# A change to a kernel

A Trainium2 kernel in raw Bass. Each change is traced through the code before it is run; then its result is given, and at the end why.

## The inputs

From the reference program:

~~~python
D_MODEL = 2048
BATCH = 1
SEQ = 256
DEPTH = 1
ATTN_WIDTH = D_MODEL // 2
HEAD_DIM = 64
N_Q_HEADS = ATTN_WIDTH // HEAD_DIM
N_KV_HEADS = 2
GROUP = N_Q_HEADS // N_KV_HEADS
KV_WIDTH = N_KV_HEADS * HEAD_DIM
WINDOW = 128
BLOCK = 128
RNN_WIDTH = D_MODEL - ATTN_WIDTH
RNN_HEAD_DIM = 128
N_RNN_HEADS = RNN_WIDTH // RNN_HEAD_DIM
CHUNK = 64
MIX_WIDTH = ATTN_WIDTH + RNN_WIDTH
D_FF = 4 * D_MODEL
IN_WIDTH = ATTN_WIDTH + 2 * KV_WIDTH + 4 * RNN_WIDTH
SPLITS = tuple(int(s) for s in np.cumsum([ATTN_WIDTH, KV_WIDTH, KV_WIDTH,
                                           RNN_WIDTH, RNN_WIDTH, RNN_WIDTH]))
EPS = 1e-6
DEPTH_2 = 2
MIX = D_MODEL
D_MLA = MIX // 2
D_CONV = MIX - D_MLA
N_HEADS = 8
NOPE_DIM = 128
ROPE_DIM = 64
V_DIM = D_MLA // N_HEADS
QK_DIM = NOPE_DIM + ROPE_DIM
Q_LORA = 512
KV_LORA = 256
ROPE_THETA = 10000.0
Q_BLOCK = 128
CONV_K = 31
IN_COLS = Q_LORA + KV_LORA + ROPE_DIM + D_MLA + 2 * D_CONV + D_CONV
_drawn_inputs = setup_inputs
def setup_inputs(seed=0):
    out = dict(first_inputs(seed))
    for name, value in second_inputs(seed + 1).items():
        if name != "x":
            out[name + "_2"] = value
    return out
def setup_inputs(seed=0):
    import zlib
    import numpy as np
    out = dict(_drawn_inputs(seed))
    spreads = {}
    factors = {'rnn_lb_logits': 8.0,
     'ada_b_2': 4.919,
     'norm_g_2': 3.803,
     'q_lat_g_2': 8.0,
     'kv_lat_g_2': 8.0,
     'q_norm_g_2': 8.0,
     'k_norm_g_2': 8.0,
     'glu_b_2': 8.0,
     'dw_b_2': 8.0,
     'conv_ln_g_2': 5.493,
     'conv_ln_b_2': 8.0,
     'b_pw_2': 8.0}
    for name, (base, spread) in spreads.items():
        noise = np.random.default_rng([zlib.crc32(name.encode()), seed]).standard_normal(out[name].shape)
        drawn = base * np.exp(spread * noise) if base else spread * noise
        out[name] = __import__('jax').numpy.asarray(drawn.astype(out[name].dtype))
    for name, factor in factors.items():
        out[name] = (out[name] * factor).astype(out[name].dtype)
    return out
~~~

## The kernel

This version passes the check below. Parts that the changes do not touch are left out, as marked.

~~~python
from contextlib import ExitStack
import numpy as np
import concourse.bass as bass
from concourse import mybir
F32 = mybir.dt.float32
F32R = mybir.dt.float32r
U32 = mybir.dt.uint32
I32 = mybir.dt.int32
ACT = mybir.ActivationFunctionType
ALU = mybir.AluOpType
AX = mybir.AxisListType
EPS = 1e-6
# ... lines 13 to 28 left out
    at, out = 0, {}
# ... lines 30 to 46 left out
def constants():
# ... lines 48 to 53 left out
    rot = np.zeros((128, 128))
# ... lines 55 to 60 left out
    hotr = np.zeros((128, 32))
# ... lines 62 to 67 left out
    causal = np.concatenate([t - p[None, :], t + 128 - p[None, :], t - p[None, :]], 1)
# ... lines 69 to 72 left out
        tt = np.array([b * 2 * m + m + i for b in range(64 // m) for i in range(m)])[None, :]
# ... lines 74 to 77 left out
    at, out = 0, {}
# ... lines 79 to 104 left out
    at = 2 * sum(OUTPUT, ()).index(g)
# ... lines 106 to 108 left out
        self.e, self.signals, self.passed = e, signals, {}
    def wait_ge(self, name, value):
        if self.passed.get(name, 0) < value:
            self.passed[name] = value
            self.e.wait_ge(self.signals[name], value)
def step(nk):
    return max(2, nk // 2)
class Course:
# ... lines 117 to 120 left out
        self.strands, self.half, self.cut, self.opened, self.pace = [], 0, 0, 0, 99
        self.turn, self.held = 0, None
    def small_bank(self):
        self.turn += 1
        if 4 + self.turn % 4 == self.held:
            self.turn += 1
        return 4 + self.turn % 4
# ... lines 128 to 168 left out
        while any(s in self.strands for s in strands):
# ... lines 170 to 173 left out
        self.pair, self.taken, self.before, self.done = pair, taken, before, first + count
        self.staggered, self.onto = staggered, onto
def weight_course(t):
# ... lines 177 to 231 left out
    group, first, stored, taken, before = {}, 0, 0, 0, {}
    for tensor, g, k0, k1, kts, w, pair in order:
# ... lines 234 to 261 left out
        before[pair] = mark
# ... lines 263 to 278 left out
def tiles(nc, ctx):
# ... lines 280 to 295 left out
    sb(ctx, "HS", [128, 256])
# ... lines 297 to 300 left out
    sb(ctx, "ST", [128, 64])
    sb(ctx, "MODC", [128, 2, 3, 16])
    for i in range(8):
        m[f"PS{i}"] = ctx.enter_context(nc.psum_tensor(f"PS{i}", [128, 512], F32))
    sb(ctx, "VT", [128, 4, 256], align=1024)
# ... lines 306 to 328 left out
    sb(ctx, "COS", [128, 256])
    sb(ctx, "SIN", [128, 256])
# ... lines 331 to 339 left out
        sb(c, "KV", [128, 3, 256])
        with ExitStack() as d:
            with ExitStack() as f:
                sb(f, "QN", [128, 8, 256], align=1024)
                sb(f, "QP", [128, 4, 256])
                sb(f, "KN", [128, 8, 256])
                sb(f, "KP", [128, 4, 256])
# ... lines 347 to 352 left out
            sb(d, "R2", [128, 256])
# ... lines 354 to 356 left out
                sb(f, "QLh", [128, 4, 256], F32R)
                sb(f, "QLl", [128, 4, 256], F32R)
            with ExitStack() as f:
                sb(f, "SQR", [128, 4, 256], align=1024)
            with ExitStack() as f:
                sb(f, "S2", [128, 8, 384], align=1024)
# ... lines 363 to 365 left out
def views(m):
    col, place = columns()[0], constant_places()[0]
    def pk(name):
        a, n = col[name]
        return m["PK"][:, a:a + n]
    def cn(name):
        a, n = place[name]
        return m["CN"][:, a:a + n]
    return pk, cn
def bc_tok(v, n):
    return v.rearrange("p (o t) -> p o t", o=1).broadcast_to([128, n, 256])
def flat(v):
    return v.rearrange("p a b -> p (a b)")
PARTS = (slice(0, 128), slice(128, 384))
# ... lines 380 to 382 left out
def tensor_program(e, m, signals, plan):
    chunks, group = plan
    pe = Queue(e, signals)
    pk, cn = views(m)
    ident, ones = cn("ident"), cn("ones")
    bank = [m[f"PS{i}"] for i in range(8)]
    free = {}
    HTh, HTl, Y, VT = m["HTh"], m["HTl"], m["Y"], m["VT"]
# ... lines 391 to 394 left out
    course = Course(chunks, split, adaptive)
    def small():
        b = course.small_bank()
        if b in free:
            pe.wait_ge(*free[b])
        return b
    def mm(b, c0, c1, lhs, rhs, st, sp, rows=slice(0, 128)):
        return e.matmul(bank[b][rows, c0:c1], lhs, rhs, start=st, stop=sp, skip_group_check=True)
# ... lines 403 to 545 left out
    flags = set()
    def attention():
        QA, KA, VA, S = m["QA"], m["KA"], m["VA"], m["S"]
# ... lines 549 to 595 left out
        free[b] = ("att_part", 1)
# ... lines 597 to 601 left out
        free[b] = ("att_root", 1)
        yield
        yield
    def recurrence():
        KK = m["KK"]
        for hh in range(2):
# ... lines 608 to 611 left out
            qr = flat(m["QR"][:, 4 * hh:4 * hh + 4, :])
# ... lines 613 to 642 left out
    def head_outputs():
        HS, SR = m["HS"], m["S"][:, :, 0:256]
        VR = Y[:, 1, :].rearrange("p (t d) -> p t d", t=2)
        for hh in range(2):
            AD = flat(m["FR"][:, 4 * hh:4 * hh + 4, :]).rearrange("p (g t) -> p g t", g=8)
            for n in range(7):
                for i in range(2 * n, 2 * n + 2) if n < 2 else ():
# ... lines 650 to 654 left out
                    pe.wait_ge(*group["w_in", VALUES[hh]].taken)
                    mm(b, 0, 128, v0, AD[:, 2 * i, :], True, True)
                    mm(b, 128, 256, v0, m["AXX"][:, hh, i, :], False, False)
                    mm(b, 128, 256, v1, AD[:, 2 * i + 1, :], False, True).then_inc(signals["r_head"], 1)
                    free[b] = ("r_out", 4 * hh + i + 1)
                if n == 3:
                    b = small()
                    pe.wait_ge("cn", 16)
# ... lines 663 to 669 left out
                if n == 5:
                    pair = [small(), small()]
                    pe.wait_ge("r_ms", hh + 1)
                    for k in range(2):
                        for i, b in enumerate(pair):
                            at = 32 * i
                            op = mm(b, 256 * k, 256 * k + 256, ident[at:at + 32, at + k:at + k + 1].broadcast_to([32, 128]),
                                    HS[at:at + 32, :], k == 0, k == 1)
                            if k:
                                op.then_inc(signals["r_wide"], 1)
                                free[b] = ("r_unit", 2 * hh + i + 1)
                yield
        for hh in range(2):
            while ("late", hh) not in flags:
                yield
    def attention_half():
        while side_a in course.strands or side_r in course.strands:
# ... lines 687 to 693 left out
    def key_latents(L):
        for n in range(6):
            if n == 1:
                b = small()
                pe.wait_ge("l_sq", 2 * L + 1)
                for i in range(2):
                    op = mm(b, 0, 256, ones, VT[:, i, :], i == 0, i == 1)
                op.then_inc(signals["l_ss"], 1)
                free[b] = ("l_root", 2 * L + 1)
            yield
    def query_latents(L):
        for n in range(6):
# ... lines 706 to 760 stand in the diff
        while ("scores", L) not in flags:
            yield
        for n in range(26):
# ... lines 764 to 770 stand in the diff
                    mm(b, 128, 384, qn[:, 128:256], kn, False, False)
                for k, b in enumerate(pair):
                    rows = slice(64 * k, 64 * k + 64)
                    mm(b, 0, 128, QP[rows, i, 0:128], KP[rows, i, 0:128], False, False)
                for k, b in enumerate(pair):
                    rows = slice(64 * k, 64 * k + 64)
                    mm(b, 128, 384, QP[rows, i, 128:256], KP[rows, i, :], False, True).then_inc(signals["a_score"], 1)
                    free[b] = ("a_in", 8 * L + 2 * i + k + 1)
            if n % 2 == 0 and 6 <= n < 22:
                h = (n - 6) // 2
                b = small()
                pe.wait_ge("a_probs", 8 * L + h + 1)
                for c in range(3):
                    op = e.transpose(bank[b][:, 128 * c:128 * c + 128], S2[:, h, 128 * c:128 * c + 128], ident)
                op.then_inc(signals["a_tp"], 1)
                free[b] = ("a_pt", 8 * L + h + 1)
            if n % 2 == 0 and 8 <= n < 24:
# ... lines 788 to 791 left out
                mm(b, 0, 256, v0, p[:, 0:256], True, False)
                mm(b, 128, 256, v1, p[:, 256:384], False, True).then_inc(signals["a_pv"], 1)
                free[b] = ("a_out", 8 * L + h + 1)
            yield
    def channel_norm(L, taps):
        UG, UV = m["UG"], m["UV"]
        while any(strand in course.strands for strand in taps):
            yield
        for n in range(15):
# ... lines 801 to 806 left out
            if n == 2:
                b = small()
                pe.wait_ge("n_part", 2 * L + 1)
                mm(b, 0, 256, ones, m["R2"][:, :], True, True).then_inc(signals["n_sum"], 1)
# ... lines 811 to 816 left out
            if n == 8:
                b = small()
                pe.wait_ge("n_part", 2 * L + 2)
                mm(b, 0, 256, ones, m["MXB"][:, :], True, True).then_inc(signals["n_ss"], 1)
# ... lines 821 to 828 left out
        free[b] = ("g_col", L + 1)
# ... lines 830 to 879 left out
    for L in range(2):
# ... lines 881 to 885 left out
        course.pace = 1
        products(group[f"w_in2_{L}", GLU_GATES[0]], *hidden, h, cols=4, early=h_early(2 + L))
        course.pace = 99
# ... lines 889 to 908 left out
            products(group[f"w_q_up_{L}", g], tile_of("QLh"), tile_of("QLl"), lambda kt: ("l_l", 2 * L + 2), cols=4)
# ... lines 910 to 929 left out
def vector_program(e, m, signals, plan):
    chunks, group = plan
    dve = Queue(e, signals)
    pk, cn = views(m)
    ident = cn("ident")
    mask_words = cn("masks").bitcast(U32)
    bank = [m[f"PS{i}"] for i in range(8)]
    X, Y, ST, HTh, HTl, VT = m["X"], m["Y"], m["ST"], m["HTh"], m["HTl"], m["VT"]
    MODC, HS, MXB = m["MODC"], m["HS"], m["MXB"]
    col = columns()[0]
    def tt(name, out, a, b, op):
        return e.tensor_tensor(out, a, b, op).then_inc(signals[name], 1)
# ... lines 942 to 958 left out
    course = Course(chunks, split, adaptive)
    def small():
        return bank[course.small_bank()]
# ... lines 962 to 977 left out
    def turn(q):
        gain = pk(("mix_pre", "mlp_pre")[q]) if q < 2 else None
# ... lines 980 to 990 left out
    flags = set()
    def attention():
        S, MX, SM = m["S"], m["MX"], m["SM"]
# ... lines 994 to 1070 left out
    def recurrence():
# ... lines 1072 to 1093 left out
        for hh in range(2):
# ... lines 1095 to 1099 left out
            qr = flat(m["QR"][:, 4 * hh:4 * hh + 4, :])
# ... lines 1101 to 1175 left out
    def head_outputs():
        HS = m["HS"]
        GR = Y[:, 0, :].rearrange("p (h t) -> p h t", h=8)
        for hh in range(2):
            OR = m["FR"][:, 4 * hh:4 * hh + 4, :]
            for n in range(7):
# ... lines 1182 to 1189 left out
                if n == 5:
                    wide = [small(), small()]
# ... lines 1192 to 1207 left out
        while side_a in course.strands or side_r in course.strands:
# ... lines 1209 to 1215 left out
    def rope_tables():
        COS, SIN, KQ = m["COS"], m["SIN"], MXB
# ... lines 1218 to 1239 left out
        for dst, shift in ((COS, 0.25), (SIN, 0.0)):
            e.tensor_scalar(KQ[:, :], SIN[:, :], float(1.0 / (2 * np.pi)), shift, ALU.mult, ALU.add).then_inc(
# ... lines 1242 to 1250 left out
            src = SIN
            for part in parts2pi:
                e.scalar_tensor_tensor(dst[:, :], KQ[:, :], -part, src[:, :], ALU.mult, ALU.add).then_inc(
# ... lines 1254 to 1256 left out
                src = dst
            if shift:
                e.tensor_scalar(dst[:, :], dst[:, :], float(np.pi / 2), None, ALU.add).then_inc(signals["rope_v"], 1)
                if after():
                    yield
            e.tensor_scalar(dst[:, :], dst[:, :], 3.1415925, -3.1415925, ALU.min, ALU.max).then_inc(
# ... lines 1263 to 1266 left out
    def convolution(L, c0):
        UV, UG = m["UV"], m["UG"]
        dw = pk(f"dw_w{L}").rearrange("p (c j) -> p c j", j=31)
# ... lines 1270 to 1274 left out
                    dve.wait_ge(name, 124 * L + n - 3)
                    e.scalar_tensor_tensor(UG[:, c, :], UV[:, c, j:j + 256], dw[:, c, j:j + 1], UG[:, c, :], ALU.mult,
                                           ALU.add).then_inc(signals[name], 1)
            yield
    def key_latents(L):
        KV, R2 = m["KV"], m["R2"]
        for n in range(6):
            if n == 1:
                course.small_bank()
            if n == 2:
# ... lines 1285 to 1291 stand in the diff
                op.then_inc(signals["l_mul"], 1)
            if n == 5:
                dve.wait_ge("l_h", 2 * L + 1)
# ... lines 1295 to 1370 stand in the diff
        while ("scores", L) not in flags:
            yield
        for n in range(26):
# ... lines 1374 to 1381 stand in the diff
                for i in range(2):
                    e.tensor_reduce(MX[:, i, h:h + 1], S2[:, h, PARTS[i]], AX.X, ALU.min).then_inc(
                        signals["a_top"], 1)
            if n % 2 == 0 and 4 <= n < 20:
                h = (n - 4) // 2
                dve.wait_ge("a_exp", 8 * L + h + 1)
                e.reciprocal(SM[:, :, h:h + 1], SM[:, :, h:h + 1]).then_inc(signals["a_add"], 1)
            if n % 2 and 9 <= n < 25:
                h = (n - 9) // 2
                dve.wait_ge(*group[f"w_in2_{L}", MLA_GATES[h // 4]].taken)
                dve.wait_ge("a_pv", 8 * L + h + 1)
                tt("a_out", MG[:, h, :], values[:, 0:256], MG[:, h, :], ALU.mult)
            if n in (17, 18, 21, 24):
                pair = (17, 18, 21, 24).index(n)
                at = slice(2 * pair, 2 * pair + 2)
                dve.wait_ge("o_h", 4 * L + pair + 1)
                tt("o_l", m["OL"][:, at, :], MG[:, at, :], m["OH"][:, at, :].bitcast(F32), ALU.subtract)
            if n % 4 == 1 and n < 16:
                scores = [small(), small()]
            if n % 2 == 0 and 6 <= n < 22:
                course.small_bank()
# ... lines 1403 to 1405 left out
    def channel_norm(L, taps):
        UG, MU, RV = m["UG"], m["R2"], MXB
        while any(strand in course.strands for strand in taps):
            yield
        for n in range(15):
# ... lines 1411 to 1418 left out
            if n == 9:
                dve.wait_ge("n_root", L + 1)
                e.reciprocal(RV[:, :], RV[:, :]).then_inc(signals["n_ms"], 1)
# ... lines 1422 to 1436 left out
    def gates(L):
# ... lines 1438 to 1440 left out
        e.scalar_tensor_tensor(ST[:, 0:16], MODC[:, L, 1, :], 1.0, pk(f"norm_g{L}"), ALU.add, ALU.mult).then_inc(
# ... lines 1442 to 1445 left out
    def gained(r, n, cg, i):
        cols = slice(512 * cg, 512 * cg + 512)
        dve.wait_ge("gain", 16 * (2 + cg if r else 1))
        dve.wait_ge("y_sq", 8 * r + 2 * cg + i + 1)
        src = Y[:, i, cols] if r and cg < 2 else bank[2 * n.pair + i][:, :]
        tt("y_gain", Y[:, i, cols], src, UR[1] if r else m["GB1"][:, cols], ALU.mult)
# ... lines 1452 to 1456 left out
    def updated(i, *cs):
        for c in cs:
            x, y = X[:, i, 512 * c:512 * c + 512], Y[:, i, 512 * c:512 * c + 512]
            e.scalar_tensor_tensor(x, y, ST[:, 42 + i:43 + i], x, ALU.mult, ALU.add).then_inc(signals["x_up"], 1)
# ... lines 1461 to 1464 left out
        updated(0, 2, 3)
        row_norm(r, n, 1)
        updated(1, 0, 1, 2)
        row_sum(54, 1, 44, 4, "x_sq", 8 * r + 8)
        updated(1, 3)
        row_rstd(54)
        scaled(0, 0, 1)
        row_sum(55, 1, 48, 4, "x_sq", 8 * r + 12)
        row_rstd(55)
        scaled(1, 0, 1)
# ... lines 1475 to 1481 stand in the diff
        e.scalar_tensor_tensor(Y[:, 0, at], X[:, 0, at], 1.0, X[:, 0, at], ALU.mult, ALU.mult,
                               accum_out=ST[:, 44 + c:45 + c]).then_inc(signals["x_sq"], 1)
    row_sum(54, 2, 44, 2, "x_sq", 4)
    row_rstd(54, 2)
    for c in range(2):
        scaled(0, c)
        scaled(1, c)
    course.start(turn(0))
    course.cut_ahead(1)
# ... lines 1491 to 1498 left out
    def added(g):
        n, part = group["w_in", g], mix_tile(m, g)
        for i in range(2):
            dve.wait_ge("joint_low", 2 * JOINT.index(g) + i + 1)
            tt("joint_sum", part[:, i, :], bank[2 * n.pair + i][:, 0:256], part[:, i, :], ALU.add)
# ... lines 1504 to 1585 left out
    for L in range(2):
# ... lines 1587 to 1598 left out
        UV, UG = m["UV"], m["UG"]
# ... lines 1600 to 1623 left out
        course.pace = 1
        course.group(group[f"w_in2_{L}", GLU_GATES[0]])
        course.pace = 99
# ... lines 1627 to 1661 left out
        before = None
# ... lines 1663 to 1670 left out
        for g in range(2):
# ... lines 1672 to 1680 left out
            op.then_inc(signals["taken"], 1)
# ... lines 1682 to 1712 left out
def scalar_program(e, m, signals, plan, t):
    chunks, group = plan
    act = Queue(e, signals)
    pk, cn = views(m)
    bank = [m[f"PS{i}"] for i in range(8)]
    X, Y, ST, HTh, HTl, VT = m["X"], m["Y"], m["ST"], m["HTh"], m["HTl"], m["VT"]
    MODC, HS, MXB = m["MODC"], m["HS"], m["MXB"]
    def split(j, i, k0, nk, w, final):
        act.wait_ge(f"raw{i % NRAW}", 16 * (i // NRAW + 1))
        if j >= NHL:
            act.wait_ge("half_done", j - NHL + 1)
        e.activation(m[f"WH{j % NHL}"][:, 0:nk * w], m[f"RAW{i % NRAW}"][:, k0 * w:(k0 + nk) * w],
                     ACT.Copy).then_inc(signals["high"], 1)
    def adaptive(i):
        pass
    course = Course(chunks, split, adaptive)
# ... lines 1729 to 1735 stand in the diff
        e.activation(ST[:, slot:slot + width], ST[:, slot:slot + width], ACT.Sqrt, scale=1.0 / 2048.0,
                     bias=EPS_COL).then_inc(signals["root"], 1)
    def root_table():
        e.activation(ST[:, 63:64], ST[:, 62:63], ACT.Sqrt)
    def turn(q):
        L = q - 2
        if q < 2:
            act.wait_ge("pk", 16)
            gain = pk(("mix_pre", "mlp_pre")[q])
        else:
            act.wait_ge("gc", L + 1)
            act.wait_ge("ada_col", 3 * L + 2)
        for kt in range(16):
            b = small()
            act.wait_ge("turned", 16 * q + kt + 1)
            if q < 2:
                e.activation(HTh[:, kt, :], b[:, 0:256], ACT.Copy, scale=gain[:, kt:kt + 1]).then_inc(
                    signals["ht_h"], 1)
            else:
                e.activation(HTh[:, kt, :], b[:, 0:256], ACT.Identity, scale=ST[:, kt:kt + 1],
                             bias=MODC[:, L, 0, kt:kt + 1])
                if kt >= 4:
                    act.wait_ge("ht_l", 16 * q + kt - 3)
                e.activation(VT[:, kt % 4, :], b[:, 0:256], ACT.Identity, scale=ST[:, kt:kt + 1],
                             bias=MODC[:, L, 0, kt:kt + 1]).then_inc(signals["ht_v"], 1)
            if kt % (4 if q == 1 else 2) == (3 if q == 1 else 1):
                yield
    flags = set()
    def attention():
        S, MX, SM, OA = m["S"], m["MX"], m["SM"], m["QA"]
        PT = Y[:, 0, 0:1536].rearrange("p (a b) -> p a b", a=4)
        for g in range(2):
            while ("query", g) not in flags:
                yield
            for n in range(-2, 25):
# ... lines 1771 to 1799 left out
                if 14 <= n < 22:
                    turned = small()
# ... lines 1802 to 1866 left out
    def head_outputs():
        HS, SR = m["HS"], m["S"][:, :, 0:256]
# ... lines 1869 to 1894 left out
    def attention_half():
        while side_a in course.strands or side_r in course.strands:
# ... lines 1897 to 1899 left out
        e.dma_start(m["CB"][:, :], t["c"].broadcast_to([128, 2048])).then_inc(signals["c"], 16)
        for i in (0, 4):
            act.wait_ge("att_out", i + 4)
            e.activation(m["AH"][:, i:i + 4, :], m["QA"][:, i:i + 4, :], ACT.Copy).then_inc(signals["mix_h"], 1)
# ... lines 1904 to 1910 left out
    def rope_tables():
# ... lines 1912 to 1914 left out
        e.activation(m["COS"][:, :], m["COS"][:, :], ACT.Sin)
        e.activation(m["SIN"][:, :], m["SIN"][:, :], ACT.Sin).then_inc(signals["rope_t"], 2)
    def convolution(L, c0):
        UV, UG = m["UV"], m["UG"]
        dw = pk(f"dw_w{L}").rearrange("p (c j) -> p c j", j=31)
        for turn_ in course.tap_steps(L, c0):
            for c in range(c0, c0 + 4) if turn_[0] == 0 else ():
                if c0:
                    act.wait_ge(*group[f"w_in2_{L}", GLU_VALUES[1]].taken)
                else:
                    act.wait_ge("glu", 2 * L + c // 2 + 1)
                e.activation(UG[:, c, :], UV[:, c, 0:256], ACT.Identity, scale=dw[:, c, 0:1],
                             bias=pk(f"dw_b{L}")[:, c:c + 1]).then_inc(signals[f"taps{c0 // 4}"], 1)
            yield
    def key_latents(L):
        KV, R2 = m["KV"], m["R2"]
        for n in range(6):
            if n == 0:
                act.wait_ge(*group[f"w_in2_{L}", KV_LATENT].taken)
                e.activation(VT[:, 0:2, :], KV[:, 0:2, :], ACT.Square).then_inc(signals["l_sq"], 1)
            if n == 1:
                b = small()
            if n == 2:
                act.wait_ge("l_ss", 2 * L + 1)
                act.wait_ge("g_out", 16 * L + 16)
# ... lines 1940 to 2004 stand in the diff
        PT = flat(VT[:, :, :])[:, 0:768].rearrange("p (a b) -> p a b", a=2)
        while ("scores", L) not in flags:
            yield
        for n in range(26):
            if n % 2 and 7 <= n < 23:
                h = (n - 7) // 2
                act.wait_ge("a_tp", 8 * L + h + 1)
                if h >= 2:
                    act.wait_ge("a_pv", 8 * L + h - 1)
                e.activation(PT[:, h % 2, :], turned[:, 0:384], ACT.Copy).then_inc(signals["a_pt"], 1)
            if n % 2 and 5 <= n < 21:
                h = (n - 5) // 2
                act.wait_ge("a_add", 8 * L + h + 1)
                for i in range(2):
                    op = e.activation(S2[:, h, PARTS[i]], S2[:, h, PARTS[i]], ACT.Copy, scale=SM[:, i, h:h + 1])
                op.then_inc(signals["a_probs"], 1)
            if n % 2 and 3 <= n < 19:
                h = (n - 3) // 2
                act.wait_ge("a_top", 16 * L + 2 * h + 2)
                for i in range(2):
                    op = e.activation(S2[:, h, PARTS[i]], S2[:, h, PARTS[i]], ACT.Exp, scale=-1.0,
                                      bias=MX[:, i, h:h + 1], accum_out=SM[:, i, h:h + 1])
                op.then_inc(signals["a_exp"], 1)
            if n in (16, 17, 20, 24):
                pair = (16, 17, 20, 24).index(n)
                at = slice(2 * pair, 2 * pair + 2)
                act.wait_ge("a_score", 8 * L + 8)
                act.wait_ge("a_out", 8 * L + 2 * pair + 2)
                e.activation(m["OH"][:, at, :], MG[:, at, :], ACT.Copy).then_inc(signals["o_h"], 1)
# ... lines 2034 to 2036 left out
            if n % 2 == 0 and 6 <= n < 22:
                turned = small()
# ... lines 2039 to 2041 left out
    def channel_norm(L, taps):
        UG, UV = m["UG"], m["UV"]
        while any(strand in course.strands for strand in taps):
            yield
        for n in range(15):
            if n == 1:
                act.wait_ge("n_sum", 2 * L + 1)
                act.wait_ge("l_h", 2 * L + 2)
                e.activation(m["R2"][:, :], b[:, 0:256], ACT.Copy).then_inc(signals["n_part"], 1)
            if n == 7:
                act.wait_ge("n_ss", 2 * L + 1)
                act.wait_ge("n_scale", 4 * L)
                act.wait_ge("rope_t", 2)
# ... lines 2055 to 2064 left out
            for f in (2 * n - 20,) if 10 <= n < 14 else ():
                act.wait_ge("n_scale", 4 * L + f // 2 + 1)
                for i in (f, f + 1):
                    op = e.activation(UG[:, i, :], UG[:, i, :], ACT.Silu, scale=pk(f"ln_g{L}")[:, i:i + 1],
                                      bias=pk(f"ln_b{L}")[:, i:i + 1])
# ... lines 2070 to 2084 left out
    def store_T(n, dst, func=ACT.Copy, scale=1.0):
# ... lines 2086 to 2095 left out
    def store_biased(n, dst, func, bias):
        act.wait_ge("half_done", n.done)
        for f in range(4):
            op = e.activation(dst(f), bank[2 * n.pair + f // 2][:, 256 * (f % 2):256 * (f % 2) + 256], func,
                              bias=bias[:, f:f + 1])
# ... lines 2101 to 2104 left out
        e.activation(junk, src, ACT.Square, accum_out=ST[:, 32 + 4 * i + cg:33 + 4 * i + cg]).then_inc(
            signals["y_sq"], 1)
    def row_square(r, i, c):
        at = slice(512 * c, 512 * c + 512)
# ... lines 2109 to 2134 left out
        at = slice(1024 * c, 1024 * c + 1024)
# ... lines 2136 to 2144 left out
    QA, KA, FR, QR = m["QA"], m["KA"], m["FR"], m["QR"]
# ... lines 2146 to 2306 left out
    for L in range(2):
# ... lines 2308 to 2313 left out
        UV, UG, QN, QP, KN, KV, V2 = (m[k] for k in ("UV", "UG", "QN", "QP", "KN", "KV", "V2"))
# ... lines 2315 to 2325 left out
        course.pace = 1
        conv_gate(GLU_GATES[0], 0)
        course.pace = 99
# ... lines 2329 to 2409 left out
    chunks, group = plan
# ... lines 2411 to 2445 left out
        signals = {name: ctx.enter_context(nc.semaphore(name)) for name in SIGNALS}
# ... lines 2447 to 2475 left out
def kernel(**inputs):
# ... lines 2477 to 2481 left out
    heads = np.concatenate([np.concatenate([r(64) + 64 * j, r(64) + 64 * (j + 8)]) for j in range(8)])
# ... lines 2483 to 2498 left out
    rope = np.concatenate([192 * h + 128 + r(64) for h in range(8)])
    kn = np.concatenate([256 * h + r(128) for h in range(8)])
# ... lines 2501 to 2507 left out
    pk = np.zeros((128, ncol), np.float32)
    def put(name, v):
        at, n = col[name]
# ... lines 2511 to 2550 left out
~~~

## The check

Each version is built for the chip and then run in the instruction-level simulator with its race detector on. The run must end, and the outputs must be finite and agree with the reference within bounds. A version can fail by a data race, a semaphore race, a deadlock, NaN or inf, wrong values, a read of memory that it has not written, or a refusal by the build. The simulator fills memory that was never written with NaN and refuses most reads of bytes that still belong to an earlier tile.

## Change 1, to the kernel above

~~~diff
--- before.py
+++ after.py
@@ -706,55 +706,81 @@
             if n == 1:
                 b = small()
                 pe.wait_ge("l_sq", 2 * L + 2)
-                for i in range(4):
-                    op = mm(b, 0, 256, ones, VT[:, i, :], i == 0, i == 3)
+                for t in range(2):
+                    for i in range(4):
+                        op = mm(b, 2 * t, 2 * t + 2, VT[:, i, 128 * t:128 * t + 128], ones[:, 0:2], t == 0 and i == 0,
+                                i == 3)
                 op.then_inc(signals["l_ss"], 1)
                 free[b] = ("l_root", 2 * L + 2)
             yield
     def heads(L):
         QP, KV, HS, SQR = m["QP"], m["KV"], m["HS"], m["SQR"]
-        for u, rope, turns in ((2 * L, 1, 1), (2 * L + 1, 4, 5)):
-            while u % 2 and ("queries", L) not in flags:
-                yield
-            for n in range(11):
-                if n == 1:
-                    b = small()
-                    course.held = b
-                    pe.wait_ge("q_rope_sq", u + 1)
+        for n in range(11):
+            if n == 1:
+                b = small()
+                course.held = b
+                pe.wait_ge("q_rope_sq", 2 * L + 1)
+                for i in range(4):
+                    op = mm(b, 0, 256, cn("half0"), SQR[:, 0, :], True, False, slice(32 * i, 32 * i + 32))
+                op.then_inc(signals["h_rope_sum"], 1)
+            if 1 <= n < 5:
+                pe.wait_ge("h_sq", 8 * L + n)
+                for k, h in enumerate((n - 1, n + 3)):
+                    at, r = 32 * (h // 2), h % 2
+                    op = mm(b, 0, 256, cn("hot2")[:, 1 - r:33 - r], VT[:, 2 * ((n - 1) % 2) + k, :], False, r == 1,
+                            slice(at, at + 32))
+                op.then_inc(signals["h_sum"], 1)
+                free[b] = ("h_root", 2 * L + 1)
+            if n == 2:
+                r = small()
+                pe.wait_ge("h_gain", 2 * L + 1)
+                mm(r, 0, 256, cn("rot"), KV[:, 2, :], True, True).then_inc(signals["h_rot"], 1)
+                free[r] = ("h_sin", 5 * L + 1)
+            if n == 5:
+                course.held = None
+            if n in (6, 8):
+                pair = [small(), small()]
+                pe.wait_ge("h_ms", 3 * L + 1)
+                for k in range(2):
+                    for i, r in enumerate(pair, n - 6):
+                        at = 32 * i
+                        op = mm(r, 256 * k, 256 * k + 256, ident[at:at + 32, at + k:at + k + 1].broadcast_to([32, 128]),
+                                HS[at:at + 32, :], k == 0, k == 1)
+                        if k:
+                            op.then_inc(signals["h_wide"], 1)
+                            free[r] = ("h_apply", 4 * L + i + 1)
+            yield
+        while ("queries", L) not in flags:
+            yield
+        for n in range(7):
+            if n == 1:
+                b = small()
+                course.held = b
+                pe.wait_ge("q_rope_sq", 2 * L + 2)
+                for t in range(2):
                     for i in range(4):
-                        op = mm(b, 0, 256, cn("hotr" if u % 2 else "half0"), SQR[:, i if u % 2 else 0, :], True, False,
-                                slice(32 * i, 32 * i + 32))
-                    op.then_inc(signals["h_rope_sum"], 1)
-                if 1 <= n < 5:
-                    pe.wait_ge("h_sq", 4 * u + n)
+                        op = mm(b, 8 * t + 2 * i, 8 * t + 2 * i + 2, SQR[:, i, 128 * t:128 * t + 128],
+                                cn("hotr")[:, 0:2], t == 0 and i == 0, False)
+                op.then_inc(signals["h_rope_sum"], 1)
+            if 1 <= n < 5:
+                pe.wait_ge("h_sq", 8 * L + 4 + n)
+                for t in range(2):
                     for k, h in enumerate((n - 1, n + 3)):
-                        at, r = 32 * (h // 2), h % 2
-                        op = mm(b, 0, 256, cn("hot2")[:, 1 - r:33 - r], VT[:, 2 * ((n - 1) % 2) + k, :], False, r == 1,
-                                slice(at, at + 32))
-                    op.then_inc(signals["h_sum"], 1)
-                    free[b] = ("h_root", u + 1)
-                for i in range(2 * n - 4, min(2 * n - 2, rope)) if n in (2, 3) else ():
-                    r = small()
-                    pe.wait_ge("h_gain", u + 1)
-                    mm(r, 0, 256, cn("rot"), QP[:, i, :] if u % 2 else KV[:, 2, :], True, True).then_inc(
-                        signals["h_rot"], 1)
-                    free[r] = ("h_sin", 5 * L + turns - rope + i + 1)
-                if n == 5:
-                    course.held = None
-                if n in (6, 8):
-                    pair = [small(), small()]
-                    pe.wait_ge("h_ms", u + 1)
-                    for k in range(2):
-                        for i, r in enumerate(pair, n - 6):
-                            at = 32 * i
-                            op = mm(r, 256 * k, 256 * k + 256, ident[at:at + 32, at + k:at + k + 1].broadcast_to([32, 128]),
-                                    HS[at:at + 32, :], k == 0, k == 1)
-                            if k:
-                                op.then_inc(signals["h_wide"], 1)
-                                free[r] = ("h_apply", 4 * u + i + 1)
-                if u % 2 and n == 8:
-                    flags.add(("scores", L))
-                yield
+                        at, r = 8 * t + 2 * (h // 2), h % 2
+                        op = mm(b, at, at + 2, VT[:, 2 * ((n - 1) % 2) + k, 128 * t:128 * t + 128],
+                                cn("hot2")[:, 1 - r:3 - r], False, r == 1)
+                op.then_inc(signals["h_sum"], 1)
+                free[b] = ("h_root", 2 * L + 2)
+            for i in range(2 * n - 4, 2 * n - 2) if n in (2, 3) else ():
+                r = small()
+                pe.wait_ge("h_gain", 2 * L + 2)
+                mm(r, 0, 256, cn("rot"), QP[:, i, :], True, True).then_inc(signals["h_rot"], 1)
+                free[r] = ("h_sin", 5 * L + 1 + i + 1)
+            if n == 5:
+                course.held = None
+            if n == 6:
+                flags.add(("scores", L))
+            yield
     def attend(L):
         QN, QP, KN, KP, V2, S2 = m["QN"], m["QP"], m["KN"], m["KP"], m["V2"], m["S2"]
         PT = flat(VT[:, :, :])[:, 0:768].rearrange("p (a b) -> p a b", a=2)
@@ -764,7 +790,8 @@
             if n % 4 == 1 and n < 16:
                 i = n // 4
                 pair = [small(), small()]
-                pe.wait_ge("h_apply", 8 * L + 4 + i + 1)
+                pe.wait_ge("h_apply", 4 * L + i + 1)
+                pe.wait_ge("h_rope", 4 * L + 4)
                 for k, b in enumerate(pair):
                     qn, kn = QN[:, 2 * i + k, :], KN[:, 2 * i + k, :]
                     mm(b, 0, 128, qn[:, 0:128], kn[:, 0:128], True, False)
@@ -1285,7 +1312,7 @@
                 dve.wait_ge("l_root", 2 * L + 1)
                 e.reciprocal(R2[:, :], R2[:, :]).then_inc(signals["l_rms"], 1)
             if n == 3:
-                dve.wait_ge("l_rms", 2 * L + 1)
+                dve.wait_ge("l_rms", L + 1)
                 for i in range(2):
                     op = e.scalar_tensor_tensor(KV[:, i, :], KV[:, i, :], pk(f"kv_lat_g{L}")[:, i:i + 1], R2[:, :],
                                                 ALU.mult, ALU.mult)
@@ -1295,76 +1322,92 @@
                 tt("l_l", m["KVl"][:, :, :], KV[:, 0:2, :], m["KVh"][:, :, :].bitcast(F32), ALU.subtract)
             yield
     def query_latents(L):
-        QL, R2 = m["QN"][:, 0:4, :], m["R2"]
+        QL = m["QN"][:, 0:4, :]
         for n in range(6):
             if n == 1:
                 course.small_bank()
+            if n in (2, 3):
+                dve.wait_ge("l_h", 2 * L + 2)
+                for i in (2 * n - 4, 2 * n - 3):
+                    op = e.scalar_tensor_tensor(m["QLl"][:, i, :], QL[:, i, :], pk(f"q_lat_g{L}")[:, i:i + 1],
+                                                m["QLh"][:, i, :].bitcast(F32), ALU.mult, ALU.subtract)
+                if n == 3:
+                    op.then_inc(signals["l_l"], 1)
+            yield
+    def heads(L):
+        KV, HS, SQR, COS, SIN, QP = m["KV"], m["HS"], m["SQR"], m["COS"], m["SIN"], m["QP"]
+        KR, KG, RQ = KV[:, 2, :], ST[:, 56 + L:57 + L], ST[:, 16:32]
+        for n in range(11):
+            if n == 1:
+                course.held = course.small_bank()
+                dve.wait_ge("q_rope_sq", 2 * L + 1)
+                e.tensor_tensor(KG, pk(f"kn{L}"), pk(f"qn{L}"), ALU.mult)
+                e.tensor_scalar(KR, KR, pk(f"kr{L}"), None, ALU.mult).then_inc(signals["h_gain"], 1)
+            if n == 3:
+                dve.wait_ge("rope_t", 2)
+                dve.wait_ge("h_rope_sum", 2 * L + 1)
+                dve.wait_ge("h_rot", 5 * L + 1)
+                tt("h_sin", SQR[:, 1, :], turned[:, 0:256], SIN[:, :], ALU.mult)
             if n == 2:
-                dve.wait_ge("l_root", 2 * L + 2)
-                e.reciprocal(R2[:, :], R2[:, :]).then_inc(signals["l_rms"], 1)
-            if n == 3:
-                dve.wait_ge("l_rms", 2 * L + 2)
-                for i in range(4):
-                    op = e.scalar_tensor_tensor(QL[:, i, :], QL[:, i, :], pk(f"q_lat_g{L}")[:, i:i + 1], R2[:, :],
-                                                ALU.mult, ALU.mult)
-                op.then_inc(signals["l_mul"], 1)
+                turned = small()
+            if n == 4:
+                dve.wait_ge("h_rot", 5 * L + 1)
+                tt("h_rope", KR, KR, COS[:, :], ALU.mult)
             if n == 5:
-                dve.wait_ge("l_h", 2 * L + 2)
-                tt("l_l", m["QLl"][:, :, :], QL, m["QLh"][:, :, :].bitcast(F32), ALU.subtract)
-            yield
-    def heads(L):
-        KV, HS, SQR, COS, SIN = m["KV"], m["HS"], m["SQR"], m["COS"], m["SIN"]
-        for u, rope, turns in ((2 * L, 1, 1), (2 * L + 1, 4, 5)):
-            while u % 2 and ("queries", L) not in flags:
-                yield
-            heads_, parts, wide_gain = ((m["QN"], m["QP"], pk(f"qn{L}")) if u % 2 else
-                                        (m["KN"], m["KP"], pk(f"kn{L}")))
-            dst, gain, spare = ((m["QP"][:, :, :], pk(f"qr{L}"), SQR) if u % 2 else
-                                (KV[:, 2:3, :], pk(f"kr{L}"), SQR[:, 1:2, :]))
-            turned = []
-            for n in range(11):
-                if n == 1:
-                    course.held = course.small_bank()
-                    dve.wait_ge("q_rope_sq", u + 1)
-                    e.tensor_scalar(dst, dst, gain, None, ALU.mult).then_inc(signals["h_gain"], 1)
-                if n in (3, 4):
-                    for i in range(2 * n - 6, min(2 * n - 4, rope)):
-                        dve.wait_ge("rope_t", 2)
-                        dve.wait_ge("h_rope_sum", u + 1)
-                        dve.wait_ge("h_rot", 5 * L + turns - rope + i + 1)
-                        tt("h_sin", spare[:, i, :], turned[i][:, 0:256], SIN[:, :], ALU.mult)
-                for i in range(2 * n - 4, min(2 * n - 2, rope)) if n in (2, 3) else ():
-                    turned.append(small())
-                if n == 4:
-                    dve.wait_ge("h_rot", 5 * L + turns)
-                    tt("h_rope", dst, dst, bc_tok(COS[:, :], rope), ALU.mult)
-                if n == 5:
-                    course.held = None
-                    dve.wait_ge("h_rope", 2 * u + 1)
-                    dve.wait_ge("h_sin", 5 * L + turns)
-                    tt("h_rope", dst, dst, spare[:, 0:rope, :], ALU.add)
-                    dve.wait_ge("h_root", u + 1)
-                    e.reciprocal(HS[:, :], HS[:, :]).then_inc(signals["h_ms"], 1)
-                if n == 9:
-                    wide = late
-                if n >= 7:
-                    i = n - 7
-                    dve.wait_ge("h_wide", 4 * u + i + 1)
-                    dve.wait_ge("h_rope", 2 * u + 2)
-                    n2 = flat(heads_[:, 2 * i:2 * i + 2, :])
-                    e.scalar_tensor_tensor(n2, n2, wide_gain, wide[i % 2][:, :], ALU.mult, ALU.mult)
-                    for lo in (0, 64):
-                        src = m["QP"][:, i, :] if u % 2 else KV[:, 2, :]
-                        op = e.tensor_tensor(parts[lo:lo + 64, i, :], src[lo:lo + 64, :],
-                                             wide[i % 2][lo:lo + 64, 4 * lo:4 * lo + 256], ALU.mult)
-                    op.then_inc(signals["h_apply"], 1)
-                if n == 6:
-                    wide = [small(), small()]
-                if n == 8:
-                    late = [small(), small()]
-                if u % 2 and n == 8:
-                    flags.add(("scores", L))
-                yield
+                course.held = None
+                dve.wait_ge("h_rope", 4 * L + 1)
+                dve.wait_ge("h_sin", 5 * L + 1)
+                tt("h_rope", KR, KR, SQR[:, 1, :], ALU.add)
+                dve.wait_ge("h_root", 2 * L + 1)
+                e.reciprocal(HS[:, :], HS[:, :]).then_inc(signals["h_ms"], 1)
+            if n == 9:
+                wide = late
+            if n >= 7:
+                i = n - 7
+                dve.wait_ge("h_wide", 4 * L + i + 1)
+                dve.wait_ge("h_rope", 4 * L + 2)
+                dve.wait_ge("h_gain", 2 * L + 1)
+                n2 = flat(m["KN"][:, 2 * i:2 * i + 2, :])
+                e.scalar_tensor_tensor(n2, n2, KG, wide[i % 2][:, :], ALU.mult, ALU.mult)
+                for lo in (0, 64):
+                    op = e.tensor_tensor(m["KP"][lo:lo + 64, i, :], KV[lo:lo + 64, 2, :],
+                                         wide[i % 2][lo:lo + 64, 4 * lo:4 * lo + 256], ALU.mult)
+                op.then_inc(signals["h_apply"], 1)
+            if n == 6:
+                wide = [small(), small()]
+            if n == 8:
+                late = [small(), small()]
+            yield
+        while ("queries", L) not in flags:
+            yield
+        turned = []
+        for n in range(7):
+            if n == 1:
+                course.held = course.small_bank()
+                dve.wait_ge("q_rope_sq", 2 * L + 2)
+                e.tensor_scalar(QP[:, :, :], QP[:, :, :], pk(f"qr{L}"), None, ALU.mult).then_inc(signals["h_gain"], 1)
+            if n in (3, 4):
+                for i in (2 * n - 6, 2 * n - 5):
+                    dve.wait_ge("h_rope_sum", 2 * L + 2)
+                    dve.wait_ge("h_rot", 5 * L + 1 + i + 1)
+                    tt("h_sin", SQR[:, i, :], turned[i][:, 0:256], SIN[:, :], ALU.mult)
+            if n in (2, 3):
+                turned += [small(), small()]
+            if n == 4:
+                dve.wait_ge("h_rot", 5 * L + 5)
+                tt("h_rope", QP[:, :, :], QP[:, :, :], bc_tok(COS[:, :], 4), ALU.mult)
+            if n == 5:
+                course.held = None
+                dve.wait_ge("h_rope", 4 * L + 3)
+                dve.wait_ge("h_sin", 5 * L + 5)
+                tt("h_rope", QP[:, :, :], QP[:, :, :], SQR[:, :, :], ALU.add)
+                dve.wait_ge("h_root", 2 * L + 2)
+                e.reciprocal(RQ, RQ).then_inc(signals["h_ms"], 1)
+            if n == 6:
+                dve.wait_ge("h_ms", 3 * L + 2)
+                e.tensor_scalar(RQ, RQ, -1.0, None, ALU.mult).then_inc(signals["h_ms"], 1)
+                flags.add(("scores", L))
+            yield
     def attend(L):
         S2, MX, SM = m["S2"], m["MX2"], m["SM2"]
         MG = Y[:, 0, :].rearrange("p (h t) -> p h t", h=8)
@@ -1374,8 +1417,12 @@
             for k in range(2) if n < 17 and n % 4 == 2 else ():
                 h = n // 2 - 1 + k
                 dve.wait_ge("a_score", 8 * L + h + 1)
-                e.scalar_tensor_tensor(S2[:, h, :], scores[k][:, 0:384], -1.0, cn("causal"), ALU.mult, ALU.add).then_inc(
-                    signals["a_in"], 1)
+                dve.wait_ge("h_ms", 3 * L + 3)
+                for i in range(2):
+                    op = e.scalar_tensor_tensor(S2[:, h, PARTS[i]], scores[k][:, PARTS[i]],
+                                                ST[:, 16 + 8 * i + h:17 + 8 * i + h], cn("causal")[:, PARTS[i]],
+                                                ALU.mult, ALU.add)
+                op.then_inc(signals["a_in"], 1)
             if n < 17 and n % 4 in (2, 3):
                 h = n // 2 - 1 + n % 2
                 dve.wait_ge("a_in", 8 * L + h + 1)
@@ -1475,7 +1522,7 @@
     UR = [flat(VT[:, 2 * i:2 * i + 2, :]) for i in range(2)]
     e.memset(ST[:, 62:63], 1.0).then_inc(signals["warm"], 1)
     e.memset(ST[:, 61:62], EPS).then_inc(signals["warm"], 1)
-    e.memset(ST[:, 60:61], EPS * 192.0).then_inc(signals["warm"], 1)
+    e.memset(ST[:, 60:61], EPS * EPS * 192.0).then_inc(signals["warm"], 1)
     for c, name in enumerate(("x0", "x0b")):
         at = slice(1024 * c, 1024 * c + 1024)
         dve.wait_ge(name, 16)
@@ -1729,7 +1776,7 @@
     def small():
         return bank[course.small_bank()]
     rows = [0]
-    EPS_COL, EPS_HEADS = ST[:, 61:62], ST[:, 60:61]
+    EPS_COL, EPS_SQUARE = ST[:, 61:62], ST[:, 60:61]
     def row_root(slot, width=1):
         rows[0] += 1
         act.wait_ge("mean", rows[0])
@@ -1940,65 +1987,84 @@
                 e.activation(R2[:, :], b[:, 0:256], ACT.Sqrt, scale=1.0 / 256.0, bias=EPS_COL).then_inc(
                     signals["l_root"], 1)
             if n == 4:
-                act.wait_ge("l_mul", 2 * L + 1)
+                act.wait_ge("l_mul", L + 1)
                 e.activation(m["KVh"][:, :, :], KV[:, 0:2, :], ACT.Copy).then_inc(signals["l_h"], 1)
             yield
     def query_latents(L):
-        QL, R2 = m["QN"][:, 0:4, :], m["R2"]
+        QL = m["QN"][:, 0:4, :]
         for n in range(6):
             if n == 0:
                 act.wait_ge("joint_sum", 2 * joint_index(Q_LATENT[1], L) + 2)
                 act.wait_ge("l_ss", 2 * L + 1)
                 e.activation(VT[:, 0:4, :], QL, ACT.Square).then_inc(signals["l_sq"], 1)
+                for i in range(4):
+                    op = e.activation(m["QLh"][:, i, :], QL[:, i, :], ACT.Copy, scale=pk(f"q_lat_g{L}")[:, i:i + 1])
+                op.then_inc(signals["l_h"], 1)
             if n == 1:
                 b = small()
             if n == 2:
                 act.wait_ge("l_ss", 2 * L + 2)
-                act.wait_ge("l_mul", 2 * L + 1)
-                e.activation(R2[:, :], b[:, 0:256], ACT.Sqrt, scale=1.0 / 512.0, bias=EPS_COL).then_inc(
-                    signals["l_root"], 1)
-            if n == 4:
-                act.wait_ge("l_mul", 2 * L + 2)
-                e.activation(m["QLh"][:, :, :], QL, ACT.Copy).then_inc(signals["l_h"], 1)
+                act.wait_ge("h_root", 2 * L)
+                e.activation(ST[:, 40:42], b[:, 0:4:2], ACT.Identity, scale=EPS * 192.0 / 512.0,
+                             bias=EPS_SQUARE).then_inc(signals["l_root"], 1)
             yield
     def heads(L):
         QP, KV, HS, SQR = m["QP"], m["KV"], m["HS"], m["SQR"]
-        for u, rope in ((2 * L, 1), (2 * L + 1, 4)):
-            while u % 2 and ("queries", L) not in flags:
-                yield
-            for n in range(11):
-                if n == 0 and u % 2:
-                    act.wait_ge(*group[f"w_q_up_{L}", 2].taken)
-                    act.wait_ge("h_apply", 4 * u)
-                    e.activation(SQR[:, :, :], QP[:, :, :], ACT.Square).then_inc(signals["q_rope_sq"], 1)
-                if n == 0 and u % 2 == 0:
-                    act.wait_ge(*group[f"w_kv_up_{L}", 3].taken)
-                    act.wait_ge("l_ss", 2 * L + 2)
-                    e.activation(SQR[:, 0, :], KV[:, 2, :], ACT.Square).then_inc(signals["q_rope_sq"], 1)
-                if n < 4:
-                    if n >= 2 or u % 2:
-                        act.wait_ge("h_sum", 4 * u + n - 1)
-                    e.activation(VT[:, 2 * (n % 2):2 * (n % 2) + 2, :],
-                                 m["QN" if u % 2 else "KN"][:, n:n + 5:4, :], ACT.Square).then_inc(
-                        signals["h_sq"], 1)
-                if n == 1:
-                    at = course.small_bank()
-                    course.held = at
-                for i in range(2 * n - 4, min(2 * n - 2, rope)) if n in (2, 3) else ():
-                    course.small_bank()
-                if n == 5:
-                    course.held = None
-                    act.wait_ge("h_sum", 4 * u + 4)
-                    act.wait_ge("h_wide", 4 * u)
-                    act.wait_ge("r_wide", 4)
-                    e.activation(HS[:, :], bank[at][:, 0:256], ACT.Sqrt, scale=1.0 if u % 2 else 1.0 / 192.0,
-                                 bias=EPS_HEADS if u % 2 else EPS_COL).then_inc(signals["h_root"], 1)
-                if n in (6, 8):
-                    course.small_bank()
-                    course.small_bank()
-                if u % 2 and n == 8:
-                    flags.add(("scores", L))
-                yield
+        for n in range(11):
+            if n == 0:
+                act.wait_ge(*group[f"w_kv_up_{L}", 3].taken)
+                act.wait_ge("l_ss", 2 * L + 2)
+                e.activation(SQR[:, 0, :], KV[:, 2, :], ACT.Square).then_inc(signals["q_rope_sq"], 1)
+            if n < 4:
+                if n >= 2:
+                    act.wait_ge("h_sum", 8 * L + n - 1)
+                e.activation(VT[:, 2 * (n % 2):2 * (n % 2) + 2, :], m["KN"][:, n:n + 5:4, :], ACT.Square).then_inc(
+                    signals["h_sq"], 1)
+            if n == 1:
+                at = course.small_bank()
+                course.held = at
+            if n == 2:
+                course.small_bank()
+            if n == 5:
+                course.held = None
+                act.wait_ge("h_sum", 8 * L + 4)
+                act.wait_ge("h_wide", 4 * L)
+                act.wait_ge("r_wide", 4)
+                e.activation(HS[:, :], bank[at][:, 0:256], ACT.Sqrt, scale=1.0 / 192.0, bias=EPS_COL).then_inc(
+                    signals["h_root"], 1)
+            if n in (6, 8):
+                course.small_bank()
+                course.small_bank()
+            yield
+        while ("queries", L) not in flags:
+            yield
+        for n in range(7):
+            if n == 0:
+                act.wait_ge(*group[f"w_q_up_{L}", 2].taken)
+                act.wait_ge("h_apply", 4 * L + 4)
+                e.activation(SQR[:, :, :], QP[:, :, :], ACT.Square).then_inc(signals["q_rope_sq"], 1)
+            if n < 4:
+                act.wait_ge("h_sum", 8 * L + 4 + n - 1)
+                e.activation(VT[:, 2 * (n % 2):2 * (n % 2) + 2, :], m["QN"][:, n:n + 5:4, :], ACT.Square).then_inc(
+                    signals["h_sq"], 1)
+            if n == 1:
+                at = course.small_bank()
+                course.held = at
+            if n in (2, 3):
+                course.small_bank()
+                course.small_bank()
+            if n == 5:
+                course.held = None
+                act.wait_ge("h_sum", 8 * L + 8)
+                act.wait_ge("a_in", 8 * L)
+                act.wait_ge("l_root", 2 * L + 2)
+                for t in range(2):
+                    op = e.activation(ST[:, 16 + 8 * t:24 + 8 * t], bank[at][:, 8 * t:8 * t + 8], ACT.Sqrt,
+                                      bias=ST[:, 40 + t:41 + t])
+                op.then_inc(signals["h_root"], 1)
+            if n == 6:
+                flags.add(("scores", L))
+            yield
     def attend(L):
         S2, MX, SM = m["S2"], m["MX2"], m["SM2"]
         MG = Y[:, 0, :].rearrange("p (h t) -> p h t", h=8)
~~~

### Trace

1. Hunks, in order.
- Tensor `query_latents`: ones-sum turned to token-major, columns 0:4 of a small bank, `l_ss`.
- Tensor `heads`: split into an 11-step key part and a 7-step query part. The query sums are token-major in columns 0:16, and `h_wide`/`h_apply` become 4 per L.
- Tensor `attend`: waits `h_apply` 4L+i+1 and `h_rope` 4L+4.
- Vector `key_latents`: `l_rms` L+1.
- Vector `query_latents`: R2 removed; QLl becomes gain*QL minus QLh.
- Vector `heads`: KG in ST[56+L], RQ in ST[16:32], and three `h_ms` per L.
- Vector `attend`: each score part is scaled by an ST column.
- ST[60] becomes EPS²·192 and is renamed EPS_SQUARE.
- Scalar `key_latents`: `l_mul` L+1. Scalar `query_latents`: QLh at n=0, ST[40:42]. Scalar `heads`: split, with square roots into ST[16:32].

2. Algebra. Does dropping the latent rms keep the result? With r² = 1/(ss/512+eps), the scaled normed query is q'/sqrt(sum q'² + 192·eps·(ss/512+eps)). The bias is `scale=EPS * 192.0 / 512.0, bias=EPS_SQUARE`, that is 192·eps·ss/512 + 192·eps². The two match. The qn gain, formerly on QN, enters through `e.tensor_tensor(KG, pk(f"kn{L}"), pk(f"qn{L}"), ALU.mult)`, applied to the nope part of the key only. `qr` is still applied to QP. Squares are taken before gains, as before.

3. Tensor latent sum. `mm(b, 2 * t, 2 * t + 2, VT[:, i, 128 * t:...], ones[:, 0:2], t == 0 and i == 0, i == 3)`: out is [128 tokens, 2]. Does t=1, i=0 without start add to stale data? The Trainium skill says the first start clears the bits of the whole bank over the written quadrants, and a write without it overwrites where the bit is clear. Columns 2:4 are untouched since the clear, so they overwrite at i=0 and add at i=1..3. ScalarE reads `b[:, 0:4:2]`, columns 0 and 2: t=0 and t=1.

4. Latent counters. `l_rms` and `l_mul` are now raised only by `key_latents`, so L=0 gives 1 and L=1 gives 2, equal to L+1. `l_sq`, `l_ss`, `l_root`, `l_h` and `l_l` keep two per L. In vector n=2,3, both trips wait for `l_h` 2L+2, and `l_l` rises on i=3 only, after the queue's earlier three. QLh is rounded from the same product that QLl subtracts it from.

5. Waits removed with R2 in `query_latents`: `l_root` 2L+2, the second `l_rms`, and ScalarE's `l_mul` 2L+1 and 2L+2. Does `channel_norm` still write R2 after the key's reader? The reader raises `l_mul` L+1, which ScalarE waits for at key n=4 before its own `l_h`; `channel_norm` then waits for `l_h` 2L+2, and both latents' increments are needed for that count. So R2's reader is behind it. The strand starts are left out; key before query is the order the counts require. QL in QN: the tensor products wait for `l_l` 2L+2, behind both readers. Which tiles share QLh's bytes is partly left out.

6. Key heads, L=0 then 1. `h_sq` 8L+n: 1..4, then 9..12. `h_wide` rises twice at n=6 and twice at n=8: 4 per L, and vector waits 4L+i+1. `h_apply` gives 1..4, then 5..8, matching `free[r]`. `h_rope`: two in key, two in query; waits 4L+1, 4L+2, 4L+3, 4L+4 agree. `h_sin`: 1+4 = 5 per L. HS is rewritten only after `h_wide` 4L. KG is read after `h_gain` 2L+1, whose raiser follows the KG write in the same FIFO queue.

7. Bank turns. Key: every engine takes one at n=1, one at n=2, two at n=6 and two at n=8. Query: one at n=1, two at n=2, two at n=3. `held` is set at n=1 and cleared at n=5 everywhere. Vector's n=3 block stands before its n=2 block, yet `turned` is set one trip earlier; in the query part trip 3 uses turned[0:2] before appending two, and trip 4 uses turned[2:4]. All three engines set "scores" at n=6. No engine drifts.

8. Query sums. Rope: columns 8t+2i..+2, lhsT SQR tile i, rhs `cn("hotr")[:, 0:2]`. Old rows 32i+k were picked by `ident[..., at + k]`, so hotr columns 0 and 1 are the two halves; head 2i+k lands in column 8t+2i+k. Nope: `hot2[:, 1 - r:3 - r]` for r=0 is columns 1:3 and for r=1 columns 0:2; the old slices 1:33 and 0:32 show column 1 as the hot one, so the sum lands in offset r. Example n=4: h=3 and 7, columns 2:4 and 6:8 for t=0, 10:12 and 14:16 for t=1. Only t=0,i=0 starts, and the 16 columns are disjoint until the adds. The bank is held until the ScalarE read after `h_sum` 8L+8.

9. RQ chain. ScalarE waits for `a_in` 8L (previous readers of ST[16:32]) and `l_root` 2L+2 (its own bias write). Vector waits for `h_root` 2L+2, reciprocal gives `h_ms` 3L+2, that is waited for, the negation gives 3L+3, and `attend` waits 3L+3. The key's is 3L+1, matching the tensor wait. ST[40:42] is rewritten after `h_root` 2L. Do other uses of ST 16:32, 40:42, 56:58 collide? Visible slots are 0:16, 32:40, 42 to 55 and 60 to 63; the remaining ones are in left-out lines.

10. Scores. Partitions of `bank[0:128]` are block 0 queries and of 128:384 block 1, so scalar column 16+8i+h with PARTS[i] is the right token. It is negative, so in0·(−scale)+causal equals the old form. One PSUM tensor input and one SBUF input are legal, and `a_in` rises once per head, on the second part.

11. Does tensor still see QN complete? The old `h_apply` wait on the QN rewrite is gone, but QN is no longer rewritten. Its reader on ScalarE follows `w_q_up` `taken` and raises `h_sq`; tensor waits for `h_sq` 8L+8 before `attend`. KN and KP are covered by `h_apply` 4L+i+1, QP by `h_rope` 4L+4. SQR's reuse by the query square is behind `h_apply` 4L+4, which follows the key's read of SQR[:,1].

12. Weighing. No fault was found in the printed lines. The riskiest new access is tensor reading QN in `attend` without a vector step between; `pe.wait_ge("h_sq", 8 * L + 4 + n)` at n=4 closes it. Remaining doubt lies in left-out lines: other waits on the recounted `h_apply`/`h_wide`, free ST columns, and the bytes under the earlier QLh write. The forecast is that it passes.

Verdict before the run: it passes the check (chance of passing: 76 in 100).

### Result

The version passed the check.

## Why change 1 passed

A near version deadlocked:

~~~text
DeadlockException: Deadlock detected!
simulate(): machine quiescent with 50 timeline(s) still parked — deadlock:
  core 0 I-15128: parked on SemWait { wait: SyncWait { sync_type: semaphore, id: 208, ant_name: Some("l_rms"), wait_mode: sem_ge_imm, wait_value: Some(3), wait_reg: None }, receive_overhead_ns: 7 }
  core 0 I-18458: parked on SemWait { wait: SyncWait { sync_type: semaphore, id: 210, ant_name: Some("l_mul"), wait_mode: sem_ge_imm, wait_value: Some(3), wait_reg: None }, receive_overhead_ns: 8 }
[cut]
~~~

From that version to this one:

~~~diff
--- before.py
+++ after.py
@@ -1313,5 +1313,5 @@
                 e.reciprocal(R2[:, :], R2[:, :]).then_inc(signals["l_rms"], 1)
             if n == 3:
-                dve.wait_ge("l_rms", 2 * L + 1)
+                dve.wait_ge("l_rms", L + 1)
                 for i in range(2):
                     op = e.scalar_tensor_tensor(KV[:, i, :], KV[:, i, :], pk(f"kv_lat_g{L}")[:, i:i + 1], R2[:, :],
@@ -1988,5 +1988,5 @@
                     signals["l_root"], 1)
             if n == 4:
-                act.wait_ge("l_mul", 2 * L + 1)
+                act.wait_ge("l_mul", L + 1)
                 e.activation(m["KVh"][:, :, :], KV[:, 0:2, :], ACT.Copy).then_inc(signals["l_h"], 1)
             yield
~~~

The easiest place to break is the recount that comes with dropping the query latents' normalisation. Before the change, `l_rms` and `l_mul` rose twice per L, once in key and once in query latents. The change deletes the query's `op.then_inc(signals["l_mul"], 1)` and its reciprocal that raised `l_rms`. Only the key's increments remain: 1 in total at L=0, 2 at L=1. The key's waits therefore must be `dve.wait_ge("l_rms", L + 1)` and `act.wait_ge("l_mul", L + 1)`, which ask for 1 and 2.

The near version kept `2 * L + 1`. That is 1 at L=0 and 3 at L=1, while the semaphore can reach only 2. Its message shows exactly this: I-15128 is parked on `l_rms` with wait_value 3, and I-18458 on `l_mul` with wait_value 3. The second follows from the first, since the key's multiply that raises `l_mul` stands behind the parked `l_rms` wait; it could not have reached 3 anyway.

The deciding rule comes from the code's counts and is confirmed by the message: a wait for a value above the total of all increments that the semaphore can get never passes. Other waits such as `l_h` 2L+2 and `l_root` 2L+1 stay right because key and query latents still raise each once per L.

The trace in hindsight. The forecast was right. Step 4 decided it: `l_rms` and `l_mul` are raised only by the key, "so L=0 gives 1 and L=1 gives 2, equal to L+1", which is the fault the near version met with 3.

Step 9 is false in "42 to 55": the printed lines show 42 to 51, 54 and 55; slots 52 and 53 are not shown.

Steps 5, 8, 9 and 12 rested partly on left-out lines: QLh's neighbours in SBUF, the constants `hot2` and `hotr`, free ST columns, and other waits on `h_apply` and `h_wide`. The pass shows that none of these failed in the simulator; a run on a chip is not run.

To carry over. When a change removes one of two increments that a semaphore got per loop pass, recount every remaining wait on it for the second pass, here from 2L+1 to L+1.
